# A change to a kernel

A Trainium2 kernel in raw Bass. Each change is traced through the code before it is run; then its result is given, and at the end why.

## The inputs

From the reference program:

~~~python
D_MODEL = 1024
BATCH = 1
SEQ = 512
DEPTH = 2
N_MIXERS = 2
NORM_EPS = 1e-6
MLA_HEADS = 8
MLA_Q_LORA = 384
MLA_KV_LORA = 256
MLA_NOPE = 128
MLA_ROPE = 64
MLA_V = 128
ROPE_THETA = 10000.0
ATTN_QBLOCK = 128
HG_HEADS = 8
HG_DK = D_MODEL // HG_HEADS
HG_DV = D_MODEL // HG_HEADS
HG_CHUNK = 64
PEER_HEADS = 8
PEER_NKEYS = 128
PEER_EXPERTS = PEER_NKEYS * PEER_NKEYS
PEER_QDIM = 256
PEER_HALF = PEER_QDIM // 2
PEER_TOPK = 16
PEER_TBLOCK = 128
kernel_name = 'hybrid_mla_hgrn2_peer'
_drawn_inputs = setup_inputs
def setup_inputs(seed: int = 0) -> dict:
    key = jax.random.key(seed)
    ks = jax.random.split(key, 20)
    n_a = (DEPTH + N_MIXERS - 1) // N_MIXERS
    n_b = DEPTH // N_MIXERS
    F = HG_HEADS * HG_DK
    E = HG_HEADS * HG_DV
    def nrm(k, shape, scale):
        return jax.random.normal(k, shape, jnp.float32) * scale
    def gain(k, shape):
        return 1.0 + 0.02 * jax.random.normal(k, shape, jnp.float32)
    return {
        'x': nrm(ks[0], (BATCH, SEQ, D_MODEL), 1.0),
        'positions': jnp.broadcast_to(jnp.arange(SEQ, dtype=jnp.int32), (BATCH, SEQ)),
        'ln_mix': gain(ks[1], (DEPTH, D_MODEL)),
        'ln_ffn': gain(ks[2], (DEPTH, D_MODEL)),
        'ln_final': gain(ks[3], (D_MODEL,)),
        'mla_w_in': nrm(ks[4], (n_a, D_MODEL, MLA_Q_LORA + MLA_KV_LORA + MLA_ROPE), D_MODEL ** -0.5),
        'mla_q_norm': gain(ks[5], (n_a, MLA_Q_LORA)),
        'mla_w_q_up': nrm(ks[6], (n_a, MLA_Q_LORA, MLA_HEADS * (MLA_NOPE + MLA_ROPE)), MLA_Q_LORA ** -0.5),
        'mla_kv_norm': gain(ks[7], (n_a, MLA_KV_LORA)),
        'mla_w_kv_up': nrm(ks[8], (n_a, MLA_KV_LORA, MLA_HEADS * (MLA_NOPE + MLA_V)), MLA_KV_LORA ** -0.5),
        'mla_w_out': nrm(ks[9], (n_a, MLA_HEADS * MLA_V, D_MODEL), (MLA_HEADS * MLA_V) ** -0.5),
        'hg_w_in': nrm(ks[10], (n_b, D_MODEL, 2 * F + 2 * E), D_MODEL ** -0.5),
        'hg_lb': nrm(ks[11], (DEPTH, F), 0.5),
        'hg_out_norm': gain(ks[12], (n_b, E)),
        'hg_w_out': nrm(ks[13], (n_b, E, D_MODEL), E ** -0.5),
        'peer_w_q': nrm(ks[14], (DEPTH, D_MODEL, PEER_HEADS * PEER_QDIM), D_MODEL ** -0.5),
        'peer_sub_keys': nrm(ks[15], (DEPTH, PEER_HEADS, 2, PEER_NKEYS, PEER_HALF), PEER_HALF ** -0.5),
        'peer_u': nrm(ks[16], (DEPTH, PEER_EXPERTS, D_MODEL), D_MODEL ** -0.5),
        'peer_v': nrm(ks[17], (DEPTH, PEER_EXPERTS, D_MODEL), (PEER_HEADS * PEER_TOPK) ** -0.5),
    }
def setup_inputs(seed=0):
    import zlib
    import numpy as np
    out = dict(_drawn_inputs(seed))
    spreads = {}
    factors = {'ln_mix': 3.158,
     'ln_ffn': 41.147,
     'ln_final': 9.027,
     'mla_q_norm': 8.0,
     'mla_kv_norm': 8.0,
     'hg_out_norm': 18.052}
    for name, (base, spread) in spreads.items():
        noise = np.random.default_rng([zlib.crc32(name.encode()), seed]).standard_normal(out[name].shape)
        drawn = base * np.exp(spread * noise) if base else spread * noise
        out[name] = __import__('jax').numpy.asarray(drawn.astype(out[name].dtype))
    for name, factor in factors.items():
        out[name] = (out[name] * factor).astype(out[name].dtype)
    return out
~~~

## The kernel

This version passes the check below. Parts that the changes do not touch are left out, as marked.

~~~python
from contextlib import ExitStack
import numpy as np
import concourse.bass as bass
from concourse import mybir
ALU = mybir.AluOpType
ACT = mybir.ActivationFunctionType
AX = mybir.AxisListType
F32 = mybir.dt.float32
F32R = mybir.dt.float32r
BF16 = mybir.dt.bfloat16
F16 = mybir.dt.float16
I32 = mybir.dt.int32
U32 = mybir.dt.uint32
P = 128
SEQ, DM = 512, 1024
TT = SEQ // P
KC = DM // P
HEADS = 8
EPS = 1e-6
Q_LORA, KV_LORA, NOPE, ROPE = 384, 256, 128, 64
QC, VC = Q_LORA // P, KV_LORA // P
Q_TILES = HEADS + HEADS * ROPE // P
PARTNER = [lane ^ 16 for lane in range(32)]
ATT_SCALE = float(NOPE + ROPE) ** -0.5
THETA = 10000.0
# ... lines 26 to 31 stand in the diff
SMALLEST_F = 2.0 ** -63
INV_2PI = 1.0 / (2.0 * np.pi)
ROUNDER = 12582912.0
TWO_PI = [6.28125, 0.0019350051879882812]
TWO_PI.append(2.0 * np.pi - TWO_PI[0] - TWO_PI[1])
PI_BELOW = 3.1415925
RING = 4
APART = 2
AFTER_VALUES = (TT - 1, *range(TT - 1))
GF = 4
GG = NKEYS // GF
DENSE_T = TT - 1
D = DENSE_T * P
FAR = TT - 1
QUADS = D // 4
HALF_QUADS = 8
HALF_TOK = 4 * HALF_QUADS
HALVES = QUADS // HALF_QUADS
ROWS = 6
EARLY_ROWS = 4
FIRST_GATHER = 12
FIRST_DVE_LOW = 36
ROUTES_AT = 38
FIRST_QUAD, END_QUAD = 41, 118
FAR_STEPS = NKEYS - 6
STREAM = [("z", 6), ("q_up", 5), ("k_up", 2), ("v_up", 2), ("mla_out", 8),
          ("pq0", 16), ("u0", NKEYS), ("v0", NKEYS),
          ("hg_q", 8), ("hg_f", 8), ("hg_i", 8), ("hg_g", 8), ("hg_out", 8),
          ("pq1", 16), ("u1", NKEYS), ("v1", NKEYS)]
BASE, N_TILES = {}, 0
for _name, _n in STREAM:
    BASE[_name] = N_TILES
    N_TILES += _n
C_ID, C_ONE, C_IOTA, C_CAUSAL, C_INV, C_SGN, C_COLS = 0, 128, 256, 384, 512, 513, 514
G_NAMES = [("mix0", KC), ("ffn0", KC), ("mix1", KC), ("ffn1", KC), ("q", QC), ("kv", VC), ("out", KC),
           ("lb0", KC), ("lb1", KC)]
G_AT, G_COLS = {}, 0
for _name, _n in G_NAMES:
    G_AT[_name] = G_COLS
    G_COLS += _n
ARENA = 26304
M_LEVEL, M_IOTA, M_PAIR, M_COLS = SEQ, SEQ + 8 * P, SEQ + 9 * P, SEQ + 9 * P + 2 * TOPK
GATE_UNIT = 4096.0
def quads_before(tile):
    return QUADS * min(max(tile - FIRST_QUAD, 0), END_QUAD - FIRST_QUAD) // (END_QUAD - FIRST_QUAD)
def dots_before(tile):
    first = FIRST_DVE_LOW - RING + 1
    return HK * min(max(tile - first, 0), NKEYS - first) // (NKEYS - first)
def dots_done_by(count):
    return next(t for t in range(NKEYS) if dots_before(t + 1) >= count)
def low_by_dve(n):
    return any(BASE[f"u{k}"] + FIRST_DVE_LOW <= n < BASE[f"v{k}"] + NKEYS for k in range(2))
def adds_before(step):
    return min(HK * step // FAR_STEPS, HK)
def lows_before(n):
    return sum(not low_by_dve(k) for k in range(n)), sum(low_by_dve(k) for k in range(n))
class Banks:
    def __init__(self):
        self.bank, self.before, self.ready, self.frees = {}, {}, {}, {}
        self.signals = 0
        self.count = {"act": 0, "dve": 0, "exp": 0, "state": 0, "kd": 0, "sum": 0, "spread": 0, "gate": 0}
        self.turn, self.last = {}, {}
    def add(self, key, frees, tile=None, banks=tuple(range(8))):
        n = self.turn.get(banks, 0)
        self.turn[banks] = n + 1
        bank = self.bank[key] = banks[n % len(banks)]
        self.before[key] = self.last.get(bank)
        self.last[bank] = key
        if tile is None:
            self.signals += 1
            self.ready[key] = ("ps_ready", self.signals)
        else:
            self.ready[key] = ("tile_used", tile + 1)
        self.count[frees] += 1
        self.frees[key] = (frees, self.count[frees])
SPREAD_AT = {(5, 6): 0, (6, 3): 1, (6, 6): 2, (7, 3): 3}
ROOTS = [(0, 4), (4, 7), (7, 8)]
def gate_parts(h, p):
    n = 8 * h + p
    return (2, 1, 2, 1, 1, 1, 0, 0)[(n - 4) % 8] if 4 <= n < 8 * HEADS - 4 else 0
def gate_finished(n):
    return n // 8 if n % 8 == 5 else None
def recurrence():
    part = 0
    while part < KC:
        yield "gate", 0, part
        part += 1
    for n in range(8 * HEADS + 2):
        h, p = divmod(n, 8)
        if n < 8 * HEADS:
            if p == 1:
                yield "kd", h, 0
            yield "a", h, p
            if p == 3:
                yield "st", h, 0
            if (h, p) in SPREAD_AT:
                yield "spread", SPREAD_AT[h, p], 0
            for k in range(gate_parts(h, p)):
                yield "gate", part // KC, part % KC
                part += 1
        if n >= 2 and (n - 2) % 8 == 7:
            yield "values", (n - 2) // 8, 0
            yield "ho", (n - 2) // 8, 0
        if n % 8 == 0 and n >= 16:
            yield "hss", n // 8 - 2, 0
    yield "spread", 4, 0
    yield "project", 0, 0
    yield "hss", HEADS - 1, 0
    yield "spread", 5, 0
    yield "spread", 6, 0
    yield "project", 2, 0
    yield "spread", 7, 0
def plan():
    b = Banks()
    def norm(k):
        for c in range(KC):
            b.add(("xT", k, c), "dve")
    def eight(name, last_tile, frees, banks=tuple(range(8))):
        for n in range(8):
            b.add((name, n), frees, last_tile if n == 7 else None, banks)
    norm(0)
    for m in range(6):
        b.add(("z", m), "dve" if m == 5 else "act", BASE["z"] + m)
        if m in (3, 5):
            b.add(("zss", m // 5), "sum")
    for m in range(Q_TILES):
        end = 3 * m + 2
        last = end % 8 == 7 or m == Q_TILES - 1
        b.add(("q_up", m), "act" if m < HEADS else "dve", BASE["q_up"] + end // 8 if last else None)
    for m in range(8):
        end = 2 * m + 1
        b.add(("k_up", m), "act", BASE["k_up"] + end // 8 if end % 8 == 7 else None)
    eight("v_up", BASE["v_up"] + VC - 1, "act")
    for n in range(4 * HEADS + AHEAD + 1):
        if n < 4 * HEADS:
            b.add(("s", n), "exp", None, (0, 1, 2, 3))
        if AHEAD <= n < 4 * HEADS + AHEAD:
            b.add(("pT", n - AHEAD), "act", None, (4, 5))
        if n > AHEAD and (n - AHEAD) % 4 == 0:
            b.add(("o", (n - AHEAD) // 4 - 1), "dve", None, (6, 7))
    eight("mla_out", BASE["mla_out"] + 7, "dve")
    def peer(layer):
        norm(2 * layer + 1)
        for n in range(17):
            if n < 16:
                b.add((f"pq{layer}", n), "act", BASE[f"pq{layer}"] + n)
            if n >= 1:
                b.add((f"sc{layer}", n - 1), "act")
        for n in range(2 * DENSE_T):
            b.add((f"v{layer}", n), "dve", BASE[f"v{layer}"] + NKEYS - 1 if n == 2 * DENSE_T - 1 else None,
                  (4, 5, 6, 7, 0, 1))
    peer(0)
    norm(2)
    for n in range(8):
        b.add(("hg_q", n), "act", BASE["hg_q"] + n)
    for n in range(8):
        b.add(("hg_f", n), "act", BASE["hg_f"] + n)
    eight("hg_i", BASE["hg_i"] + 7, "act", (2, 3, 6, 0, 1, 4, 5, 7))
    for what, h, p in recurrence():
        if what == "a":
            b.add(("a", h, p), "dve", None, (0, 1))
        elif what == "gate":
            if p == 0:
                b.add(("hg_g", h), "gate", BASE["hg_g"] + h, (6,))
        elif what not in ("values", "project"):
            b.add((what, h), *{"spread": ("spread", None, (4,)), "kd": ("kd", None, (4,)), "st": ("state", None, (5,)),
                               "ho": ("act", None, (7,)), "hss": ("sum", None, (5,))}[what])
    eight("hg_out", BASE["hg_out"] + 7, "dve", (0, 1, 2, 3, 6, 7, 5, 4))
    peer(1)
    return b
def model(nc, x, pos, consts, masks, gains, fgain, frows, mla_t, hg_t, pq_t, keys_t, u_t, u_rows, v_t, out):
    jobs = plan()
    ctx = ExitStack()
    with ctx:
        def sb(name, shape, dt=F32):
            return ctx.enter_context(nc.sbuf_tensor(name, shape, dt))
        sems = {}
        def sem(name):
            if name not in sems:
                sems[name] = ctx.enter_context(nc.semaphore(name))
            return sems[name]
        acts_dram = nc.dram_tensor("acts_dram", [NKEYS, P, D], F32, kind="Internal").ap()
        gates_dram = nc.dram_tensor("gates_dram", [GG, P, HALVES, GF, HALF_TOK], F32, kind="Internal").ap()
        PS = ctx.enter_context(nc.psum_tensor("PS", [P, 8, 512], F32))
        w_raw = sb("w_raw", [P, RING, 1024])
        w_hi = sb("w_hi", [P, RING, 1024], F32R)
        w_lo = sb("w_lo", [P, RING, 1024], F32R)
        x_hi = sb("x_hi", [P, KC, SEQ], F32R)
        x_lo = sb("x_lo", [P, KC, SEQ], F32R)
        resid = sb("resid", [P, TT, DM])
        const = sb("const", [P, C_COLS])
        mask_bits = sb("mask_bits", [P, M_COLS], mybir.dt.uint16)
        mask = mask_bits[:, :].bitcast(BF16)
        gain = sb("gain", [P, G_COLS])
        stat = sb("stat", [P, 16])
        arena = sb("arena", [P, ARENA])
        row_top, row_rec, row_bias, row_sum = (
            [stat[:, AHEAD * n + k:AHEAD * n + k + 1] for k in range(AHEAD)] for n in range(4))
        ident = const[:, C_ID:C_ID + P]
        ones = const[:, C_ONE:C_ONE + P]
        iota = const[:, C_IOTA:C_IOTA + P]
        causal = const[:, C_CAUSAL:C_CAUSAL + P]
        keep = mask[:, 0:SEQ]
        iota_pairs = mask[:, M_IOTA:M_PAIR].rearrange("p (e w) -> p e w", w=2)
        pair16 = mask[:, M_PAIR:M_COLS].rearrange("p (a w) -> p a w", w=2)
        level_mask = [mask[:, SEQ + P * n:SEQ + P * (n + 1)] for n in range(8)]
        def f32(ap):
            return ap.bitcast(F32)
        def cut(offset, *shape):
            n = int(np.prod(shape))
            ap = arena[:, offset:offset + n]
            if len(shape) == 1:
                return ap
            names = "abcd"[:len(shape)]
            return ap.rearrange(f"p ({' '.join(names)}) -> p {' '.join(names)}", **dict(zip(names, shape)))
        zT = cut(0, 5, SEQ)
        cosT, sinT = cut(3584, SEQ), cut(4096, SEQ)
        tmp = cut(4608, 4, SEQ)
        qn, kn = cut(6656, HEADS, SEQ), cut(10752, HEADS, SEQ)
        qr, kr = cut(14848, 4, SEQ), cut(16896, SEQ)
        vtok = cut(17408, TT, DM)
        pT = cut(21504, 2, TT, SEQ)
        prob = cut(0, AHEAD, SEQ)
        posi = tmp[:, 1, :].bitcast(I32)
        scaled = cut(22176, TT, DM)
        act_st = cut(0, RING, D)
# ... lines 258 to 317 left out
        def tile_order(k):
            return AFTER_VALUES if k in (2, 4) else tuple(range(TT))
# ... lines 320 to 328 left out
        def was_freed(eng, key):
            frees, count = jobs.frees[key]
            eng.wait_ge(freed[frees], count)
        def wait_low(eng, n):
            by_pool, by_dve = lows_before(n)
            if low_by_dve(n):
                eng.wait_ge(dve_low, by_dve + 1)
            else:
                eng.wait_ge(pool_low, by_pool + 1)
# ... lines 338 to 362 left out
        def _(sp):
# ... lines 364 to 367 left out
            def load_range(name, count, first=0):
                tiles = blocks[name]
                for k in range(first, first + count):
# ... lines 371 to 379 left out
            def experts(layer):
# ... lines 381 to 383 left out
                was_freed(sp, ("mla_out", 7) if layer == 0 else ("hg_out", 7))
# ... lines 385 to 436 left out
        def _(pool):
            def lows(first, end):
                for n in range(first, end):
# ... lines 440 to 442 left out
            def gather(layer, first, end):
                for k in range(first, end):
# ... lines 445 to 489 left out
        def _(act):
# ... lines 491 to 523 left out
            def norm(k, last_tile=None):
                rstd_of_resid(k)
                if k == 0:
                    for n in range(2):
                        high(n, n, 0)
                    act.wait_ge(sem("gain_in"), 16)
                else:
                    for n in range(last_tile - APART + 1, last_tile + 1):
                        next_high(n)
                for c in range(KC):
                    g = G_AT[["mix0", "ffn0", "mix1", "ffn1"][k]] + c
                    ready(act, ("xT", k, c))
                    act.activation(x_hi[:, c, :], PSb(("xT", k, c)), ACT.Copy,
                                   scale=gain[:, g:g + 1]).then_inc(sem("x_high"), 1)
# ... lines 538 to 540 left out
            norm(0)
# ... lines 542 to 613 left out
            for n in range(8 - APART):
                next_high(BASE["mla_out"] + n)
            def experts(layer):
# ... lines 617 to 620 left out
                norm(2 * layer + 1, bq - 1)
# ... lines 622 to 664 left out
                for s in range(2 * NKEYS):
# ... lines 666 to 672 left out
                    if s < 2 * NKEYS - APART:
# ... lines 674 to 684 left out
            norm(2, BASE["v0"] + NKEYS - 1)
# ... lines 686 to 710 left out
            def decay(h):
                act.wait_ge(sem("cumulated"), h + 1)
                if h >= 2:
                    was_freed(act, ("st", h - 2))
# ... lines 715 to 733 left out
            def roots(b):
                first, last = ROOTS[b]
                was_freed(act, ("hss", last - 1))
                act.activation(root_sq[:, first:last, :], mean_sq[:, first:last, :], ACT.Sqrt)\
# ... lines 738 to 752 left out
            was_freed(act, ("hg_i", 1))
# ... lines 754 to 792 left out
            for n in range(8 - APART):
# ... lines 794 to 797 left out
        def _(dve):
# ... lines 799 to 819 left out
            def norm(k, name=None, scale=scale_rows):
                for i in range(TT + 1):
                    if i == 1 and k in (2, 4):
                        scale(k, 0)
                    if i < TT and (i or k not in (2, 4)):
                        if name is not None:
                            add_to_resid(name, tile_order(k)[i])
                        if i >= 2 or i == 1 and k not in (2, 4):
                            scale(k, i - 1)
                        mean_square(k, i)
                    if i == TT:
                        scale(k, i - 1)
                if scale is not scale_rows:
                    return
                for c in range(KC):
                    g = G_AT[["mix0", "ffn0", "mix1", "ffn1"][k]] + c
                    dve.wait_ge(sem("x_high"), KC * k + c + 1)
                    free(dve.scalar_tensor_tensor(x_lo[:, c, :], PSb(("xT", k, c)), gain[:, g:g + 1],
                                                  f32(x_hi[:, c, :]), ALU.mult, ALU.subtract),
                         ("xT", k, c))
            def add_to_resid(name, t):
# ... lines 841 to 844 left out
                was_freed(dve, (name, 2 * t + 1))
                dve.sem_inc(sem("resid_done"), 1)
            dve.memset(stat[:, 12:13], 1.0).then_inc(sem("one_made"), 1)
            norm(0)
# ... lines 849 to 874 left out
            def square_of_latent(m):
                was_freed(dve, ("z", m))
                dve.tensor_tensor(qn[:, m, :], zT[:, m, :], zT[:, m, :], ALU.mult)\
                   .then_inc(sem("latent_sq"), 1)
            def latent_mean(n):
# ... lines 880 to 882 left out
                was_freed(dve, ("zss", n))
# ... lines 884 to 910 left out
            was_freed(dve, ("q_up", Q_TILES - 1))
            dve.sem_inc(sem("rotated"), 1)
            def row_max(n):
# ... lines 914 to 916 left out
                if n >= AHEAD:
                    was_freed(dve, ("s", n - AHEAD))
# ... lines 919 to 931 left out
            for n in range(4 * HEADS):
                w = (n % 4 + 1) * P
                was_freed(dve, ("s", n))
# ... lines 935 to 1000 left out
            def experts(layer):
                bu, bv = BASE[f"u{layer}"], BASE[f"v{layer}"]
                norm(2 * layer + 1, "mla_out" if layer == 0 else "hg_out")
                dve.wait_ge(sem("far_gain_in"), 16 * (layer + 1))
                dve.tensor_tensor(far_x, scaled[:, FAR, :], far_gain, ALU.mult).then_inc(sem("far_scaled"), 1)
                for n in range(16):
                    was_freed(dve, (f"sc{layer}", n))
# ... lines 1008 to 1118 left out
            norm(2, "v0")
            out_gain = gain[:, G_AT["out"]:G_AT["out"] + HEADS]
            chain(dve.tensor_scalar(out_gain, out_gain, 0.5, None, ALU.mult))
            for h in range(HEADS):
                was_freed(dve, ("hg_f", h))
# ... lines 1124 to 1148 left out
            def mask_level(n):
# ... lines 1150 to 1158 left out
                was_freed(dve, ("a", h, p - 1))
# ... lines 1160 to 1177 left out
            def gate_head(h):
                was_freed(dve, ("ho", h))
                was_freed(dve, ("hg_g", h))
# ... lines 1181 to 1191 left out
            def head_rstd(b):
                first, last = ROOTS[b]
                dve.wait_ge(sem("head_root"), b + 1)
                dve.reciprocal(rstd[:, first:last, :], root_sq[:, first:last, :]).then_inc(sem("head_rstd"), 1)
            def gated(h):
# ... lines 1197 to 1199 left out
                was_freed(dve, ("spread", h))
# ... lines 1201 to 1205 left out
            for n in range(8 * HEADS):
                h, k = divmod(n, 8)
                scale_level(n)
                if n >= 2:
                    mask_level(n - 2)
                if k == 3 and h >= 2:
                    head_mean(h - 2)
                if gate_finished(n) is not None:
                    gate_silu(gate_finished(n))
                if k == 6:
                    dve.wait_ge(sem("decay"), h + 1)
                    states(h)
                if k == 7:
                    if h >= 1:
                        gate_head(h - 1)
                    dve.wait_ge(sem("level_x"), (h + 1) * LEVELS)
                    dve.tensor_tensor(gq[:, h, :], gq[:, h, :], e_all[:, h % 2, :], ALU.mult)\
                       .then_inc(sem("q_decayed"), 1)
                if (h, k) == (5, 5):
                    head_rstd(0)
                if (h, k) in ((6, 1), (6, 6), (7, 1), (7, 6)):
                    gated({(6, 1): 0, (6, 6): 1, (7, 1): 2, (7, 6): 3}[h, k])
                if (h, k) in ((7, 1), (7, 3), (7, 5)):
                    gated_low(k // 2)
            mask_level(8 * HEADS - 2)
            mask_level(8 * HEADS - 1)
            gated_low(3)
            head_mean(6)
            head_rstd(1)
            gated(4)
            gate_head(7)
            head_mean(7)
            gated(5)
            gated_low(4)
            head_rstd(2)
            gated(6)
            gated_low(5)
            gated(7)
            gated_low(6)
            gated_low(7)
            experts(1)
            dve.wait_ge(sem("product_made"), 2 * NKEYS)
            dve.sem_inc(sem("final_free"), 1)
            def scale_final(k, i):
                t = tile_order(k)[i]
                if i == 0:
                    dve.wait_ge(sem("fgain_in"), 16)
                reciprocal_root(k, i)
                dve.scalar_tensor_tensor(final[:, t, :], resid[:, t, :], stat[:, t:t + 1], final_gain,
                                         ALU.mult, ALU.mult).then_inc(sem("final_made"), 1)
            norm(4, "v1", scale_final)
        @block.tensor
        def _(pe):
            def begin(key):
                if jobs.before[key] is not None:
                    was_freed(pe, jobs.before[key])
            def end(mm, key):
                return mm.then_inc(sem(jobs.ready[key][0]), 1)
            def three(ps, wh, wl, xh, xl, start, stop):
                pe.matmul(ps, wh, xh, start=start, stop=False)
                pe.matmul(ps, wh, xl, start=False, stop=False)
                return pe.matmul(ps, wl, xh, start=False, stop=stop)
            def across(ps, slot, normed=None, first=0, last=KC):
                cols = ps.shape[-1]
                for kc in range(first, last):
                    if normed is not None:
                        was_freed(pe, ("xT", normed, kc))
                    w = slice(kc * P, (kc + 1) * P)
                    mm = three(ps, w_hi[:, slot, w], w_lo[:, slot, w], x_hi[:, kc, 0:cols], x_lo[:, kc, 0:cols],
                               kc == 0, kc == KC - 1)
                return mm
            def projection(name, m, normed=None):
                n = BASE[name] + m
                wait_low(pe, n)
                begin((name, m))
                end(across(PSb((name, m)), n % RING, normed if m == 0 else None), (name, m))
            def half_row(name, kcs, x_at, kc, n):
                slot, xc = (BASE[name] + kc) % RING, x_at + kc
                t, w = slice(n // 2 * P, n // 2 * P + P), slice(n % 2 * 512, n % 2 * 512 + 512)
                if kc == 0:
# ... lines 1286 to 1297 stand in the diff
                        if t == 0:
                            wait_low(pe, BASE[name] + kc)
                            x_wait(kc)
                        for n in (2 * t, 2 * t + 1):
                            mm = half_row(name, kcs, x_at, kc, n)
                            if kc == kcs - 1:
                                end(mm, (name, n))
                        if t == TT - 1 and kc < kcs - 1:
                            mm.then_inc(tile_used, 1)
            def norm(k):
                for i, t in enumerate(tile_order(k)):
                    pe.wait_ge(sem("scaled"), TT * k + i + 1)
                    for c in range(KC):
                        if i == 0:
                            begin(("xT", k, c))
                        mm = pe.transpose(PSb(("xT", k, c))[:, t * P:(t + 1) * P],
                                          scaled[:, t, c * P:(c + 1) * P], ident)
                        if i == TT - 1:
                            end(mm, ("xT", k, c))
            pe.wait_ge(sem("ident_in"), 16)
            norm(0)
            pe.wait_ge(sem("const_in"), 16)
            def sum_of_squares(n, ms):
                begin(("zss", n))
                for m in ms:
                    pe.wait_ge(sem("latent_sq"), m + 1)
                    mm = pe.matmul(PSb(("zss", n)), ones, qn[:, m, :], start=m == ms[0], stop=m == ms[-1])
                end(mm, ("zss", n))
            for k in range(4):
                projection("z", k, 0)
            sum_of_squares(0, range(QC))
            projection("z", 4)
            wait_low(pe, BASE["z"] + 5)
            begin(("z", 5))
            for kc in range(KC):
                mm = across(PSb(("z", 5)), (BASE["z"] + 5) % RING, None, kc, kc + 1)
                if kc < QC + VC:
                    mm.then_inc(sem("latent_room"), 1)
            end(mm, ("z", 5))
            sum_of_squares(1, range(QC, QC + VC))
            def blocks_of(name, count, kcs, x_at):
                for m in range(count):
                    begin((name, m))
                    for kc in range(kcs):
                        b = kcs * m + kc
                        n = BASE[name] + b // 8
                        w = slice(b % 8 * P, b % 8 * P + P)
                        if name == "q_up" and m == 0:
                            pe.wait_ge(sem("latent_low"), kc + 1)
                        if b % 8 == 0:
                            wait_low(pe, n)
                        mm = three(PSb((name, m)), w_hi[:, n % RING, w], w_lo[:, n % RING, w],
                                   x_hi[:, x_at + kc, :], x_lo[:, x_at + kc, :], kc == 0, kc == kcs - 1)
                        if b % 8 == 7 and kc < kcs - 1:
                            mm.then_inc(tile_used, 1)
                    end(mm, (name, m))
            blocks_of("q_up", Q_TILES, QC, 0)
            pe.wait_ge(sem("latent_low"), QC + VC)
            blocks_of("k_up", 8, VC, QC)
# ... lines 1357 to 1362 stand in the diff
                    w, q, part = (qt + 1) * P, slice(qt * P, qt * P + P), slice(h % 2 * 64, h % 2 * 64 + 64)
                    begin(("s", n))
                    s = PSb(("s", n))[:, 0:w]
                    pe.matmul(s, qn[:, h, q], kn[:, h, 0:w], start=True, stop=False)
                    end(pe.matmul(s, qr[part, h // 2, q], kr[part, 0:w], start=False, stop=True), ("s", n))
# ... lines 1368 to 1373 stand in the diff
                        mm = pe.transpose(PSb(("pT", k))[:, j * P:(j + 1) * P],
                                          prob[:, k % AHEAD, j * P:(j + 1) * P], ident)
                    end(mm, ("pT", k))
                if n > AHEAD and (n - AHEAD) % 4 == 0:
                    h = (n - AHEAD) // 4 - 1
# ... lines 1379 to 1390 stand in the diff
                    pe.sem_inc(gates_made, 4)
                norm(2 * layer + 1)
                for n in range(17):
                    if n < 16:
                        key = (f"pq{layer}", n)
                        wait_low(pe, bq + n)
                        begin(key)
                        end(across(PSb(key), (bq + n) % RING, 2 * layer + 1 if n == 0 else None), key)
                    if n >= 1:
                        key = (f"sc{layer}", n - 1)
                        begin(key)
                        if n == 1:
                            pe.wait_ge(sem("keys_in"), 16 * (layer + 1))
                        was_freed(pe, (f"pq{layer}", n - 1))
                        for t in range(TT):
                            mm = pe.matmul(PSb(key)[:, t * P:(t + 1) * P], qT[:, (n - 1) % 2, t * P:(t + 1) * P],
                                           keysT[:, n - 1, :], start=True, stop=True)
                        end(mm, key)
                was_freed(pe, (f"sc{layer}", 15))
                def route_rows():
                    for n in range(3):
                        pe.wait_ge(*((sem("routed"), layer + 1) if n < 2 else (sem("gates"), layer + 1)))
                        for t in range(DENSE_T):
                            src = ids[:, n, t, :] if n < 2 else top[:, t].rearrange("p h k -> p (h k)")
                            mm = pe.transpose(PS[:, 4 + n, t * P:(t + 1) * P], src, ident)
                        mm.then_inc(sem("routeT_ps"), 1)
                def spread(q):
                    pe.wait_ge(sem("routeT"), layer + 1)
                    pe.wait_ge(onehots, QUADS // 2 * layer + q // 2 + 1)
                    pe.wait_ge(gate_moved, QUADS * layer + q + 1)
                    o = q // 2 % 2
                    for k in range(4):
                        for w in range(2):
                            mm = pe.matmul(PS[:, 4 + q % 4, k * P:(k + 1) * P], onehot1[:, o, q % 2 * 4 + k],
                                           onehot2[:, o, w, q % 2 * 4 + k], start=w == 0, stop=w == 1)
                    mm.then_inc(gates_made, 1)
                for c in range(NKEYS):
                    if c == ROUTES_AT:
                        route_rows()
                    for q in range(quads_before(c), quads_before(c + 1)):
                        spread(q)
                    wait_low(pe, bu + c)
                    pe.wait_ge(gelu_done, NKEYS * layer + c + 1)
                    across(PS[:, c % 4, 0:D], (bu + c) % RING).then_inc(tile_used, 1)
                pe.wait_ge(gate_moved, QUADS * (layer + 1) + 4)
                def value_rows(c, n):
                    xh, xl = product_at(x_hi, c), product_at(x_lo, c)
                    key, w = (f"v{layer}", n), slice(n % 2 * 512, n % 2 * 512 + 512)
                    mm = three(PSb(key), xh[:, n // 2], xl[:, n // 2], w_hi[:, (bv + c) % RING, w],
                               w_lo[:, (bv + c) % RING, w], c == 0, c == NKEYS - 1)
                    return end(mm, key) if c == NKEYS - 1 else mm
                for c in range(NKEYS - APART):
                    wait_low(pe, bv + c)
                    pe.wait_ge(sem("product_low"), NKEYS * layer + c + 1)
                    for n in range(2 * DENSE_T):
                        if c == 0 and n == 4:
                            pe.wait_ge(gelu_done, NKEYS * (layer + 1) + 2)
                        mm = value_rows(c, n)
                    mm.then_inc(tile_used, 1)
                for t in range(DENSE_T):
                    for c in range(NKEYS - APART, NKEYS):
                        if t == 0:
                            wait_low(pe, bv + c)
                            pe.wait_ge(sem("product_low"), NKEYS * layer + c + 1)
                        for n in (2 * t, 2 * t + 1):
                            mm = value_rows(c, n)
                        if t == DENSE_T - 1 and c < NKEYS - 1:
                            mm.then_inc(tile_used, 1)
                pe.wait_ge(gelu_done, NKEYS * (layer + 1) + 4)
            experts(0)
            norm(2)
            for name in ("hg_q", "hg_f"):
                for m in range(8):
                    projection(name, m, 2 if name == "hg_q" else None)
            token_major("hg_i", 8, 0, lambda kc: None, APART)
            def upper(ap, p):
                return ap.rearrange("p (b s m) -> p b s m", s=2, m=P >> p)[:, :, 1]
            for what, h, p in recurrence():
                if what == "kd":
                    begin(("kd", h))
# ... lines 1471 to 1490 left out
                elif what == "st":
                    begin(("st", h))
                    if h == 0:
                        was_freed(pe, ("hg_i", 7))
                    was_freed(pe, ("kd", h))
# ... lines 1496 to 1525 left out
                elif what == "project":
                    for kc in (h, h + 1):
                        wait_low(pe, BASE["hg_out"] + kc)
                        pe.wait_ge(sem("gated_low"), kc + 1)
                        for n in range(4):
                            half_row("hg_out", 8, 0, kc, n)
                elif what == "values":
                    begin(("ho", h))
                    was_freed(pe, ("a", h, LEVELS))
# ... lines 1535 to 1539 left out
                else:
                    was_freed(pe, ("st", h))
# ... lines 1542 to 1547 left out
            for kc in range(4):
                for n in range(4, 8):
                    mm = half_row("hg_out", 8, 0, kc, n)
                mm.then_inc(tile_used, 1)
            token_major("hg_out", 8, 0, lambda kc: pe.wait_ge(sem("gated_low"), kc + 1), APART, 4)
# ... lines 1553 to 1626 left out
~~~

## The check

Each version is built for the chip and then run in the instruction-level simulator with its race detector on. The run must end, and the outputs must be finite and agree with the reference within bounds. A version can fail by a data race, a semaphore race, a deadlock, NaN or inf, wrong values, a read of memory that it has not written, or a refusal by the build. The simulator fills memory that was never written with NaN and refuses most reads of bytes that still belong to an earlier tile. The race detector takes semaphore waits and drains, with what follows from them, as order. Queue order serves between TensorE's matmuls and transposes, except in the row-tile case below; on another engine it does not order a compute instruction's write after an earlier compute instruction's read, whatever the distance. It also counts as data races, when nothing orders them, two engines on one PSUM bank and 32-partition quadrant, reads included; two matmuls from different row tiles of one tiling mode into one bank and quadrant; and two Pool instructions in which different Q7 cores both read or both write the same 16 partitions, the cores being counted from each operand's start partition. A wait on an engine's compute instruction covers its earlier compute instructions. Most reads of SBUF or PSUM bytes last written under another tensor's name are refused, padding included.

## Change 1, to the kernel above

~~~diff
--- before.py
+++ after.py
@@ -26,6 +26,7 @@
 NKEYS, TOPK = 128, 16
 HK = HEADS * TOPK
 AHEAD = 3
+OUT_EARLY = [(kc, n) for kc in range(3) for n in range(2)]
 LEVELS = 7
 STAIRS = 8 * TOPK + 8
 LOWEST = -3.0e38
@@ -1286,12 +1287,13 @@
                     begin((name, n))
                 return three(PSb((name, n)), x_hi[:, xc, t], x_lo[:, xc, t], w_hi[:, slot, w],
                              w_lo[:, slot, w], kc == 0, kc == kcs - 1)
-            def token_major(name, kcs, x_at, x_wait, apart=1, first=0):
+            def token_major(name, kcs, x_at, x_wait, apart=1, first=0, early=()):
                 for kc in range(first, kcs - apart):
                     wait_low(pe, BASE[name] + kc)
                     x_wait(kc)
                     for n in range(8):
-                        mm = half_row(name, kcs, x_at, kc, n)
+                        if (kc, n) not in early:
+                            mm = half_row(name, kcs, x_at, kc, n)
                     mm.then_inc(tile_used, 1)
                 for t in range(TT):
                     for kc in range(kcs - apart, kcs):
@@ -1357,6 +1359,12 @@
             token_major("v_up", VC, QC, lambda kc: None)
             pe.wait_ge(sem("rotated"), 1)
             was_freed(pe, ("k_up", 7))
+            def out_rows(kcs):
+                for kc in kcs:
+                    wait_low(pe, BASE["mla_out"] + kc)
+                    was_freed(pe, ("o", kc))
+                    for n in range(2):
+                        half_row("mla_out", 8, 0, kc, n)
             for n in range(4 * HEADS + AHEAD + 1):
                 if n < 4 * HEADS:
                     h, qt = n // 4, n % 4
@@ -1368,6 +1376,8 @@
                 if AHEAD <= n < 4 * HEADS + AHEAD:
                     k = n - AHEAD
                     h, qt = k // 4, k % 4
+                    if k == 4 * HEADS - 1:
+                        out_rows(range(2))
                     pe.wait_ge(sem("prob"), k + 1)
                     begin(("pT", k))
                     for j in range(qt + 1):
@@ -1379,12 +1389,14 @@
                     begin(("o", h))
                     if h == 0:
                         was_freed(pe, ("v_up", 7))
+                    if h == HEADS - 1:
+                        out_rows(range(2, 3))
                     was_freed(pe, ("pT", 4 * h + 3))
                     for j in range(TT):
                         mm = pe.matmul(PSb(("o", h))[:, j * P:SEQ], vtok[:, j, h * P:(h + 1) * P],
                                        pT[:, h % 2, j, j * P:SEQ], start=j == 0, stop=j == TT - 1)
                     end(mm, ("o", h))
-            token_major("mla_out", 8, 0, lambda kc: was_freed(pe, ("o", kc)), APART)
+            token_major("mla_out", 8, 0, lambda kc: was_freed(pe, ("o", kc)), APART, 0, OUT_EARLY)
             def experts(layer):
                 bu, bv, bq = BASE[f"u{layer}"], BASE[f"v{layer}"], BASE[f"pq{layer}"]
                 if layer == 0:
~~~

### Trace

**Step 1. Hunks in order.**
- Constant `OUT_EARLY` = (kc, n) for kc 0..2, n 0..1: six half rows.
- `token_major` gains `early=()`; in its first loop, pairs in `early` are not issued. Touches `mm` and `tile_used`.
- New `out_rows(kcs)`: waits `wait_low` on mla_out tile kc and `was_freed(("o", kc))`, then issues `half_row("mla_out", 8, 0, kc, n)` for n = 0, 1. Touches the PSUM banks of ("mla_out", 0) and ("mla_out", 1), `x_hi`, `x_lo`, `w_hi`, `w_lo`.
- In the attention loop, at k == 31, `out_rows(range(2))` stands before the `prob` wait and before `begin(("pT", 31))`.
- At h == 7 in the `o` branch, `out_rows(range(2, 3))` stands before the wait on ("pT", 31).
- The closing `token_major("mla_out", ...)` call passes `OUT_EARLY`. `plan()` is not touched.

**Step 2. Skipped halves in `token_major`.** Are the six early halves issued exactly once? With kcs = 8 and apart = 2, the first loop runs kc 0..5. It skips n = 0, 1 for kc 0, 1, 2 and issues n = 2..7 there; kc 3..5 issue all eight. The second loop takes kc 6, 7. `mm` is always set, by n = 2..7, and `mm.then_inc(tile_used, 1)` sits on n = 7, later on the queue than the early halves. The Trainium skill's TensorE page says matmuls start and complete in program order, so that increment also covers the early reads of the slot. Other callers keep `early=()`. This place is sound.

**Step 3. Which banks do ("mla_out", 0) and ("mla_out", 1) have?** `add` counts turns per tuple of banks. Adds with the default tuple `range(8)` before mla_out:
- norm(0): 8.
- z: 6, and zss at m = 3 and 5: 2, total 16.
- q_up: Q_TILES = 8 + 8·64/128 = 12, total 28.
- k_up: 8, total 36.
- v_up: 8, total 44.

The attention keys use other tuples, (0,1,2,3), (4,5) and (6,7), with turns of their own. So mla_out n takes turn 44 + n: bank 4 for n = 0, bank 5 for n = 1, then 6, 7, 0, 1, 2, 3.

**Step 4. Who held those banks before?** `self.before[key] = self.last.get(bank)` takes the last key planned in that bank. pT k goes to (4, 5)[k % 2], for k = 0..31. The last in bank 4 is pT 30 and the last in bank 5 is pT 31. In `plan()`, `eight("mla_out", ...)` comes after the whole attention loop, so:
- `before[("mla_out", 0)]` = ("pT", 30).
- `before[("mla_out", 1)]` = ("pT", 31).

Both pT keys free through "act", and the count for pT 31 is one above that for pT 30, since s keys count on "exp" and o keys on "dve".

**Step 5. The loop by hand.** AHEAD = 3, n runs 0..35.
- n = 3: k = 0, transposes for pT 0, bank 4. The condition `k == 31` is false.
- n = 7: k = 4, then the branch (7 − 3) % 4 == 0 gives `o` for h = 0.
- n = 33: k = 30, pT 30 in bank 4 is issued and signalled.
- n = 34: k = 31. No `s` is left, since n ≥ 32. `out_rows(range(2))` runs first.
- n = 35: `o` for h = 7.

**Step 6. Inside `out_rows(range(2))` at n = 34.** For kc = 0: `wait_low` for mla_out tile 0 depends on weight preparation whose order partly lies in left-out lines. `was_freed(pe, ("o", 0))` asks for the release of `o` 0, issued at n = 7, so it can be met. Then n = 0: `half_row` with kc == 0 runs `begin(("mla_out", 0))`, waiting for pT 30 to be freed; its transposes stand earlier on the queue, so that can be met.

Then n = 1: `begin(("mla_out", 1))` becomes `was_freed(pe, ("pT", 31))`, a wait on the act release count of pT 31.

**Step 7. Can that wait be met?** The transposes that fill pT 31 are `pe.transpose(PSb(("pT", k))...)` followed by `end(mm, ("pT", k))`, printed after `out_rows(range(2))` in the same branch of the same TensorE stream. The release of pT 31 is ACT's evacuation of that bank, which needs the `ps_ready` count that only `end(mm, ("pT", 31))` gives. TensorE, however, stands in front of that instruction at the wait.

Could another act release fill the count? The counter is one per "act" key in plan order. The keys after pT 31 that free through act are pq0 and sc0, whose PSUM results TensorE makes later still. ACT's evacuation lines are left out, but the plan gives this count to pT 31. A release ahead of its transposes would break the use that the existing `was_freed(pe, ("pT", 4 * h + 3))` makes of it: h = 7 names pT 31 and then reads its copy from `pT`.

So the cycle is: TensorE at `begin(("mla_out", 1))` waits for ACT's release of pT 31; ACT waits for TensorE's pT 31 transposes, which are behind that wait. The order is static and occurs on every schedule.

**Step 8. Would TensorE look past the wait?** The skill's TensorE page limits reordering to pulling LDWEIGHTS ahead; matmuls stay in order, and a transpose is a matmul. A later transpose does not overtake the stream's wait.

**Step 9. The remaining places.** `out_rows(range(2, 3))` at n = 35 has kc = 2, so it calls no `begin`. It waits on `o` 2 and on the low of mla_out tile 2. Whether ACT prepares that tile's high part in time partly lies in left-out lines, though the printed `next_high(BASE["mla_out"] + n)` loop follows the unseen attention section. TensorE never reaches this place.

Operands of the early matmuls are the same slices as before: `x_hi[:, kc, t]` for t = 0, guarded by the same `o` release. Both halves would be separate banks, so their `start` clears do not meet each other.

**Step 10. Weighing.** The certain fault is the self-wait of steps 6 and 7: bank 5 is assigned to ("mla_out", 1) directly after pT 31, and its first use now stands ahead of pT 31 on the engine that must write it. The wait itself prevents a premature overwrite of bank 5, so no race or wrong value precedes the stall. The forecast is that the run will not end: TensorE, ACT and those dependent on them will wait for ever.

Verdict before the run: it deadlocks (chance of passing: 3 in 100).

### Result

The version deadlocked.

~~~text
DeadlockException: Deadlock detected!
simulate(): machine quiescent with 32 timeline(s) still parked — deadlock:
  core 0 I-103: parked on SemWait { wait: SyncWait { sync_type: semaphore, id: 111, ant_name: Some("pool_low"), wait_mode: sem_ge_imm, wait_value: Some(20), wait_reg: None }, receive_overhead_ns: 0 }
  core 0 I-10736: parked on SemWait { wait: SyncWait { sync_type: semaphore, id: 178, ant_name: Some("o_high"), wait_mode: sem_ge_imm, wait_value: Some(8), wait_reg: None }, receive_overhead_ns: 7 }
  core 0 I-18102: parked on SemWait { wait: SyncWait { sync_type: semaphore, id: 102, ant_name: Some("act_freed"), wait_mode: sem_ge_imm, wait_value: Some(61), wait_reg: None }, receive_overhead_ns: 29 }
[cut]
~~~

## Trying a fix

Step 7 found this fault. The parked `act_freed` wait for 61 is its wait: 5 z, 8 q_up, 8 k_up, 8 v_up and 32 pT releases put pT 31 at 61. The two early outputs need banks not awaiting pT 31; s 28 and s 29 leave such banks.

~~~diff
--- before.py
+++ after.py
@@ -171,5 +171,5 @@
         if n > AHEAD and (n - AHEAD) % 4 == 0:
             b.add(("o", (n - AHEAD) // 4 - 1), "dve", None, (6, 7))
-    eight("mla_out", BASE["mla_out"] + 7, "dve")
+    eight("mla_out", BASE["mla_out"] + 7, "dve", (0, 1, 2, 3, 6, 7, 5, 4))
     def peer(layer):
         norm(2 * layer + 1)
~~~

Outputs 0 and 1 now take banks 0 and 1, after s 28 and s 29, whose probabilities TensorE has already awaited. The default turn becomes 44 instead of 52, and hg_out starts at turn 8: modulo 8 neither changes, so later banks stay. The release order stays too. `hg_out` already uses this tuple with `add_to_resid`. The remaining risk is mla_out tile 2's low before `o` 7; the parked `pool_low` 20 suggests earlier tiles are likely prepared. Chance of passing: 88 in 100.

The patched version passed the check.

The run confirms that the early half rows can run from banks 0 and 1, and that the low of mla_out tile 2 does not wait for `o` 7; the forecast guessed at left-out lines there. The patch cures the fault and keeps all six early half rows, though `("xT", 1, 0)` now takes bank 4 after mla_out 7 instead of mla_out 0. The patched version was not run on a chip.

## Why change 1 failed

The deciding rule comes from the code: `begin` waits for the release of the bank's previous key in the plan, so the work that fills that key must already stand ahead of the wait on the same stream. Before the change, `token_major("mla_out", ...)` ran only after the attention loop.

A chip would hang too: the Trainium skill's page on hangs names unsatisfiable waits as a cause.

The trace in hindsight. The forecast was right. Steps 3, 4, 6 and 7 decided it, and their turns and banks hold. One sentence of step 7 is false as written: pq0 and sc0 are not the only later keys that free through act, since hg_q, hg_f, hg_i, ho, pq1 and sc1 do too. TensorE makes all of them later still, so the conclusion stands.

Step 7 rested partly on ACT's left-out evacuation lines, and step 6 on unseen lines for `wait_low` of tile 0. The patched version left that wait in place and passed. It also settles step 9's doubt: kc = 2 still runs before the matmuls of `o` 7, so the low of tile 2 comes in time. The printed `next_high` loop after the attention section did not mean that it came too late.

To carry over. When PSUM work is moved earlier in an engine's stream while a static plan still assigns its bank, look up the bank's previous key and confirm that its producer already stands ahead of the moved wait.
